# A change to a kernel

A Trainium2 kernel in raw Bass. Each change is traced through the code before it is run; then its result is given, and at the end why.

## The inputs

From the reference program:

~~~python
D_MODEL = 1024
BATCH = 1
SEQ = 256
DEPTH = 1
DEC_BATCH = 8
DEC_SEQ = 8
PAST_LEN = 2048
PAGE_SIZE = 128
N_META = 16
HEAD_DIM = 64
A_WIDTH = D_MODEL // 2
A_HEADS = A_WIDTH // HEAD_DIM
B_WIDTH = D_MODEL // 2
B_HEADS = B_WIDTH // HEAD_DIM
W_LORA = 64
A_LORA = 64
G_LORA = 128
A_PROJ = 3 * A_WIDTH + W_LORA + A_LORA + G_LORA
B_PROJ = 3 * B_WIDTH + B_HEADS
P_TOTAL = A_PROJ + B_PROJ + 2 * D_MODEL
N_GROUPS = 4
EXP_PER_GROUP = 8
N_EXPERTS = N_GROUPS * EXP_PER_GROUP
TOP_K_IN_GROUP = 2
EXPERT_FF = D_MODEL // 4
Q_BLOCK = 128
RMS_EPS = 1e-6
GN_EPS = 64e-5
NEG_INF = -1e30
kernel_name = 'rwkv7_fox_gated_hier_moe_step'
~~~

The reference program's inputs, by name, type and shape:

~~~text
x_prompt: float32 [1, 256, 1024]
x_sample: float32 [8, 8, 1024]
cache_k: float32 [1, 160, 128, 8, 64]
cache_v: float32 [1, 160, 128, 8, 64]
cache_logf: float32 [1, 160, 128, 8]
state_rwkv: float32 [1, 8, 8, 64, 64]
state_shift: float32 [1, 8, 1792]
page_table: int32 [8, 16]
meta_tokens: float32 [16, 1024]
ln1_w: float32 [1, 1024]
w_in: float32 [1, 1024, 5384]
rwkv_mu: float32 [1, 1792]
rwkv_w0: float32 [1, 512]
rwkv_w2: float32 [1, 64, 512]
rwkv_a0: float32 [1, 512]
rwkv_a2: float32 [1, 64, 512]
rwkv_g2: float32 [1, 128, 512]
rwkv_k_k: float32 [1, 512]
rwkv_k_a: float32 [1, 512]
rwkv_r_k: float32 [1, 8, 64]
rwkv_lnx_w: float32 [1, 512]
rwkv_lnx_b: float32 [1, 512]
fox_q_norm: float32 [1, 64]
fox_k_norm: float32 [1, 64]
fox_f_bias: float32 [1, 8]
proj_a: float32 [1, 512, 1024]
proj_b: float32 [1, 512, 1024]
w_out: float32 [1, 1024, 1024]
ln2_w: float32 [1, 1024]
router_grp: float32 [1, 1024, 4]
router_exp: float32 [1, 1024, 32]
exp_w1: float32 [1, 32, 1024, 256]
exp_w3: float32 [1, 32, 1024, 256]
exp_w2: float32 [1, 32, 256, 1024]
ln_f: float32 [1024]
~~~

## The kernel

This version passes the check below. Parts that the changes do not touch are left out, as marked.

~~~python
import math
import concourse.bass as bass
from concourse import mybir
from contextlib import ExitStack
DM, SEQ, NMETA, HD = 1024, 256, 16, 64
DB, DS = 8, 8
PAGE, NPAGES = 128, 16
AW = BW = DM // 2
NH = AW // HD
NPAIR = NH // 2
LORA, GL = 64, 128
AP_ = 3 * AW + 2 * LORA + GL
NG, EPG, FF = 4, 8, 256
NE = NG * EPG
LP = NMETA + SEQ
NS = DB * DS
T = LP + NS
P = 128
# ... lines 19 to 21 left out
ATILES = AP_ // P
ZC = 1 + LP + DB * (1 + DS)
# ... lines 24 to 28 left out
SLOTS, SLOT = 8, 2048
# ... lines 30 to 38 left out
        self.eng, self.sem, self.n, self.at = eng, sem, 0, 0
# ... lines 40 to 45 left out
        self.fills = [0] * SLOTS
class Space:
    def __init__(self, tensor, lo, hi):
        self.t, self.at, self.hi = tensor, lo, hi
    def __call__(self, *shape, parts=P):
        n = math.prod(shape)
        assert self.at + n <= self.hi, (self.at, n, self.hi)
        v = self.t[0:parts, self.at:self.at + n]
        self.at += n
        if len(shape) > 1:
            names = [f"d{i}" for i in range(len(shape))]
            v = v.rearrange(f"p ({' '.join(names)}) -> p {' '.join(names)}",
                            **{a: s for a, s in zip(names[1:], shape[1:])})
        return v
def bc(ap, axis, n):
    shape = list(ap.shape)
    return ap.unsqueeze(axis).broadcast_to(shape[:axis] + [n] + shape[axis:])
def build(nc, A, O):
    f32, i32 = mybir.dt.float32, mybir.dt.int32
    ALU, ACT, AX = mybir.AluOpType, mybir.ActivationFunctionType, mybir.AxisListType
    add, sub, mult, vmax, vmin = ALU.add, ALU.subtract, ALU.mult, ALU.max, ALU.min
    ctx = ExitStack()
    sems = {}
    def S(name):
        if name not in sems:
            sems[name] = nc.alloc_semaphore(name=name)
        return sems[name]
# ... lines 73 to 76 left out
    with ctx:
        NF = 53000
        arena = ctx.enter_context(nc.sbuf_tensor("arena", [P, NF], f32))
        pt_row = ctx.enter_context(nc.sbuf_tensor("pt_row", [1, DB * NPAGES], i32))
        pt_col = ctx.enter_context(nc.sbuf_tensor("pt_col", [P, 1], i32))
        bank = [ctx.enter_context(nc.psum_tensor(f"bank{i}", [P, 512], f32)) for i in range(8)]
        slot = [arena[:, i * SLOT:(i + 1) * SLOT] for i in range(SLOTS)]
        full = [S(f"slot_full{i}") for i in range(SLOTS + 7)]
        keep = Space(arena, SLOTS * SLOT, NF)
        ident = keep(P)
# ... lines 87 to 100 left out
        obT = keep(NPAIR, T)
        q_all = keep(DB, NPAIR, 2 * DS)
        knT = keep(NPAIR, NS)
        newmask = keep(DB, NH, DS, parts=DS)
        base = keep.at
# ... lines 106 to 136 left out
        A_vs = O["v_s"].rearrange("(b t) n -> b t n", t=DS)
        def page_numbers(sp, s, b):
            return [sp.value_load(pt_row[0:1, bass.ds(b * NPAGES + 4 * (s % 4) + n, 1)], min_val=0,
                                  max_val=A["ck"].shape[0] - 1) for n in range(4)]
        def load_pages(sp, s, pages):
            src = A["ck"] if s < 4 else A["cv"]
            for n in range(4):
                sp.dma_start(slot[s][:, n * BW:(n + 1) * BW],
                             src[bass.ds(pages[n], 1)].rearrange("a p n -> (a p) n")).then_inc(full[s], 16)
# ... lines 146 to 154 left out
        aslots = [6, 7, 0, 1, 2, 3, 4]
        with nc.Block("proj") as block:
# ... lines 157 to 249 left out
            def _(act):
# ... lines 251 to 259 left out
                for i, n in enumerate(ROWS):
                    act.wait_ge(S(f"x_in{i}"), 16 if i == 1 else 32)
                    nc.scalar.activation(junk[0:n, i, :], xt[0:n, i, :], ACT.Square,
                                         accum_out=ss[0:n, i:i + 1]).then_inc(S("ss_ready"), 1)
# ... lines 264 to 384 left out
            def _(dve):
# ... lines 386 to 456 left out
                for e in range(2):
                    src = qkT[e * HD:(e + 1) * HD, 0:4, LP:T].rearrange("p g (b t) -> p b g t", b=DB)
# ... lines 459 to 476 left out
        C = len(cases)
        with nc.Block("fox") as block:
# ... lines 479 to 482 left out
            def _(pool):
                ch = Chain(pool, S("fox_pool"))
                ch(nc.gpsimd.memset(fq, 0.0))
                start, per = ch.n, 6
# ... lines 487 to 532 left out
            def _(act):
                with act.Fori(0, NPAIR) as g:
                    for m, (e, i) in enumerate(cases):
                        nq, nk = NQ[i], NK[i]
                        act.wait_ge(S("fnm_ready"), g * C + m + 1)
                        nc.scalar.activation(fs[0:nq, m, 0:nk], fs[0:nq, m, 0:nk], ACT.Exp, bias=fnm[0:nq, m:m + 1],
                                             accum_out=fsum[0:nq, m:m + 1]).then_inc(S("fe_ready"), 1)
# ... lines 540 to 552 left out
            def _(dve):
                ch = Chain(dve, S("fox_dve"))
                dve.sem_inc(S("fo_sb"), 1)
                per = 3 * C
# ... lines 557 to 597 left out
        with nc.Block("rwkv_pre") as block:
# ... lines 599 to 635 left out
            def _(act):
# ... lines 637 to 643 left out
                for g in range(NPAIR):
                    act.wait_ge(S("a_ps"), g + 1)
                    nc.scalar.activation(av[:, g, :], bank[4 + g][:, 0:T], ACT.Sigmoid,
                                         bias=prm[:, A0 + g:A0 + g + 1]).then_inc(S("a_sb"), 1)
# ... lines 648 to 746 left out
        with nc.Block("rwkv_pairs") as block:
            @block.sync
            def _(sp):
                sview = A["state"].rearrange("b (g h) v k -> g b v h k", h=2)
                sp.sem_inc(S("rw_free"), 1)
                with sp.Fori(0, NPAIR) as g:
                    sp.wait_ge(S("st_ps"), g + 1)
                    for b in range(DB):
                        sp.dma_start(stin[:, b, :].rearrange("p (h k) -> p h k", h=2),
                                     sview[bass.ds(g, 1), b].rearrange("a v h k -> (a v) h k")).then_inc(S("st_in"), 16)
# ... lines 757 to 767 left out
            def _(pool):
# ... lines 769 to 771 left out
                start, per = ch.n, 15
# ... lines 773 to 933 left out
            def _(act):
                with act.Fori(0, NPAIR) as g:
# ... lines 936 to 939 left out
                    nc.scalar.activation(vtm, b3(1), ACT.Copy).then_inc(S("vtm_sb"), 1)
                    act.wait_ge(S("beT_ps"), g + 1)
                    nc.scalar.activation(betm, b3(0), ACT.Copy).then_inc(S("betm_sb"), 1)
                    act.wait_ge(S("keT_ps"), g + 1)
                    nc.scalar.activation(ketm, b3(1), ACT.Copy).then_inc(S("betm_sb"), 1)
                    act.wait_ge(S("bv_ps"), g + 1)
                    nc.scalar.activation(rr[:, :, 1], bank[2][:, 0:NT * P].rearrange("p (j h v) -> p j h v", j=NT, h=2),
                                         ACT.Copy, scale=-1.0).then_inc(S("bv_sb"), 1)
                    act.wait_ge(S("rw_free"), g + 1)
                    for n, (mt, m) in enumerate(((x2t, x2), (x1t, x1), (x2t, None))):
                        for h in range(2):
# ... lines 951 to 953 left out
                            nc.scalar.activation(mt[:, h], b3(6 + h), ACT.Copy).then_inc(S("sqt_sb"), 1)
                        if m is not None:
                            for h in range(2):
                                act.wait_ge(S("sq_ps"), g * 4 + 2 * n + h + 1)
                                nc.scalar.activation(m[:, h], b3(h), ACT.Copy).then_inc(S("sq_sb"), 1)
# ... lines 959 to 964 left out
                    nc.scalar.activation(wt, b3(1), ACT.Copy).then_inc(S("wt_sb"), 1)
                    act.wait_ge(S("ox_ps"), g + 1)
                    nc.scalar.activation(otmp, bank[4][:, 0:T], ACT.Copy).then_inc(S("ox_sb"), 1)
                    for i, (lo, hi) in enumerate(((0, 4), (4, 8), (8, 9))):
                        act.wait_ge(S("so_ps"), g * 3 + i + 1)
                        nc.scalar.activation(sout[:, lo:hi, :], bank[5 + i][0:HD, 0:(hi - lo) * P]
                                             .rearrange("p (i t) -> p i t", t=P), ACT.Copy).then_inc(S("so_sb"), 1)
# ... lines 972 to 975 left out
            def _(dve):
                ch = Chain(dve, S("pair_dve"))
                per = 12
                dve.sem_inc(S("pair_done"), 1)
                with dve.Fori(0, NPAIR) as g:
                    ch.n, ch.at = 0, g * per
                    def masked(b, dst, msk, ps, sb):
                        for h in range(2):
                            dve.wait_ge(S(ps), g * 2 + h + 1)
                            nc.vector.tensor_tensor(dst[:, h], b3(b[h]), msk, mult).then_inc(S(sb), 1)
                    def reduce_r(n, op, last=False):
                        for h in range(2):
# ... lines 988 to 991 left out
                            nc.vector.tensor_tensor(v, v, b3(4 + h).rearrange("p j (a k) -> p j a k", a=2), op)\
                                .then_inc(S("r_ready" if last else "r_step"), 1)
# ... lines 994 to 1007 left out
                    for q in range(2):
                        dve.wait_ge(S("us_ps"), g * 2 + q + 1)
                        nc.vector.tensor_tensor(us[:, 4 * q:4 * q + 4, :], bank[6 + q][:, :]
                                                .rearrange("p (b v) -> p b v", b=4),
                                                bc(rr[:, 2, 1].rearrange("p h v -> p (h v)"), 1, 4), add)\
                            .then_inc(S("us_raw"), 1)
                    dve.wait_ge(S("xm2_ready"), g + 1)
                    for c in range(NCH):
                        j, r, s = c // 8, slice(32 * (c % 8 // 2), 32 * (c % 8 // 2) + 32), c % 2
# ... lines 1017 to 1021 left out
                        for h in range(2):
                            d = slice(h * HD, (h + 1) * HD)
# ... lines 1024 to 1028 left out
                    ch(nc.vector.tensor_reduce(ut, us.rearrange("p b v -> p v b"), AX.X, add))
# ... lines 1030 to 1032 left out
                    for h in range(2):
                        d = slice(h * HD, (h + 1) * HD)
                        ch(nc.vector.tensor_copy(snew[d, 0, :], sbd[d, NCH % 2, d]))
                        ch(nc.vector.tensor_tensor(snew[d, 1:, :], s0bd[d, :, d], bc(ppend[d, NCH:], 2, HD), mult))
# ... lines 1037 to 1044 left out
                    for j, n in enumerate(ROWS):
                        c = slice(j * P, j * P + n)
                        o = nc.vector.tensor_tensor(ar[:, AL, bass.ds(g, 1), c].rearrange("p a t -> p (a t)"),
# ... lines 1048 to 1052 left out
                    assert ch.n == per, ch.n
        retire()
        low = Space(arena, base, base + ATILES * ZC)
# ... lines 1056 to 1058 left out
        with nc.Block("rwkv_post") as block:
# ... lines 1060 to 1074 left out
                nc.scalar.activation(osq, osq, ACT.Sqrt).then_inc(S("ort_ready"), 1)
            @block.vector
            def _(dve):
                ch = Chain(dve, S("post_dve"))
                for g in range(NPAIR):
                    dve.wait_ge(S("om_ps"), g + 1)
                    nc.vector.scalar_tensor_tensor(out=oo[:, g, :], in0=bank[g][:, 0:T], scalar=-1.0 / HD, in1=oT(g),
                                                   op0=mult, op1=add).then_inc(S("oc_ready"), 1)
                dve.wait_ge(S("oc_ready"), 4)
                for g in range(NPAIR):
                    dve.wait_ge(S("ov_ps"), g + 1)
                    ch(nc.vector.tensor_scalar(osq[:, g, :], bank[4 + g][:, 0:T], 1.0 / HD, GN_EPS, mult, add))
                dve.sem_inc(S("ov_ready"), 1)
                dve.wait_ge(S("ort_ready"), 1)
                ch(nc.vector.reciprocal(f4(osq), f4(osq)))
                ch(nc.vector.tensor_tensor(oo, oo, osq, mult))
                for g in range(NPAIR):
                    ch(nc.vector.tensor_scalar(oo[:, g, :], oo[:, g, :], prm[:, LNW + g:LNW + g + 1],
                                               prm[:, LNB + g:LNB + g + 1], mult, add))
                ch(nc.vector.tensor_tensor(oo, oo, bonus, add))
# ... lines 1095 to 1151 stand in the diff
                ch = Chain(pool, S("cache_pool"))
                nc.gpsimd.indirect_dma_start(lfg, None, A["clf"], bass.IndirectOffsetOnAxis(ap=pt_col[:, 0:1], axis=0))\
                    .then_inc(S("lfg_in"), 16)
# ... lines 1155 to 1184 stand in the diff
                    nc.tensor.matmul(bank[2 + q][:, :], tri_key, lfT[:, 4 * q:4 * q + 4, :].rearrange("p h n -> p (h n)"),
# ... lines 1186 to 1383 stand in the diff
        h2 = sp6(NT, DM)
        mark6 = sp6.at
# ... lines 1386 to 1392 stand in the diff
            @block.sync
            def _(sp):
                sp.dma_start(xt6[0:NMETA, 0, :], A["meta"]).then_inc(S("xr_in"), 16)
                sp.dma_start(xt6[NMETA:P, 0, :], A["xp"][0:P - NMETA, :]).then_inc(S("xr_in"), 16)
                sp.dma_start(xt6[:, 1, :], A["xp"][P - NMETA:2 * P - NMETA, :]).then_inc(S("xr_in"), 16)
                sp.dma_start(xt6[0:NMETA, 2, :], A["xp"][2 * P - NMETA:SEQ, :]).then_inc(S("xr_in"), 16)
                sp.dma_start(xt6[NMETA:ROWS[2], 2, :], A["xs"]).then_inc(S("xr_in"), 16)
                for n in range(SLOTS, WO + 4):
                    dd, part = divmod(n - SLOTS, 3)
                    sp.wait_ge(S("mg_ps"), 8 * dd + (2, 6, 8)[part])
                    sp.dma_start(slot[n % SLOTS], merge_load(n)).then_inc(full[n % SLOTS], 16)
                for j in range(QE):
                    dd, part = divmod(SLOTS + j, 3)
                    sp.wait_ge(S("mg_ps"), 8 * dd + (2, 6, 8)[part])
                    expert_load(sp, 0, 0, j)
            @block.tensor
            def _(pe):
                def have(n):
                    pe.wait_ge(full[n % SLOTS], mfills[n % SLOTS] + 16 * (n // SLOTS + 1))
                for d in range(ND):
# ... lines 1413 to 1418 left out
                    w = slot[n % SLOTS].rearrange("p (k a n) -> p k a n", k=KT, a=2)
# ... lines 1420 to 1426 left out
                    w = slot[n % SLOTS].rearrange("p (d a k n) -> p d a k n", d=2, a=2, k=4)
                    for a, src in enumerate((gate, obT)):
                        for k in range(4):
                            mm = nc.tensor.matmul(bank[b0 + 2 + a][:, 0:T], w[:, d % 2, a, k, :], src[:, k, :],
# ... lines 1431 to 1433 left out
                for k in range(KT):
# ... lines 1435 to 1437 left out
                    w = slot[n % SLOTS].rearrange("p (k n) -> p k n", k=2)
# ... lines 1439 to 1502 left out
        with nc.Block("route") as block:
            @block.sync
            def _(sp):
                sp.dma_start(lnb2, ln_row[1, :].partition_broadcast(P)).then_inc(S("ln2_in"), 16)
                sp.dma_start(wr, A["w_r"]).then_inc(S("wr_in"), 16)
# ... lines 1508 to 1524 left out
            def _(act):
                act.wait_ge(S("rz"), 1)
                for i, n in enumerate(ROWS):
                    nc.scalar.activation(jk[0:n, i, :], h2[0:n, i, :], ACT.Square,
                                         accum_out=ss[0:n, i:i + 1]).then_inc(S("ss2"), 1)
                act.wait_ge(S("ms2"), 1)
                nc.scalar.activation(rt, ms, ACT.Sqrt).then_inc(S("rt2"), 1)
                for i, n in enumerate(ROWS):
                    act.wait_ge(S("x2T_ps"), 2 * i + 2)
                    nc.scalar.activation(x2T[:, 4:8, i * P:i * P + n],
                                         bank[2 * i + 1][:, :].rearrange("p (k t) -> p k t", k=4)[:, :, 0:n],
                                         ACT.Copy).then_inc(S("x2T_b"), 1)
                act.wait_ge(S("eg_in"), 1)
                nc.scalar.activation(eg, eg, ACT.Exp).then_inc(S("eg_out"), 1)
                act.wait_ge(S("e12_in"), 1)
                nc.scalar.activation(e12, e12, ACT.Exp).then_inc(S("e12_out"), 1)
# ... lines 1541 to 1570 left out
            def _(dve):
# ... lines 1572 to 1597 left out
                def first(x, m, d, w, oh):
# ... lines 1599 to 1677 left out
        with nc.Block("moe") as block:
# ... lines 1679 to 1694 left out
            def _(pe):
# ... lines 1696 to 1709 left out
                def hidden(q):
# ... lines 1711 to 1713 left out
                    for k in range(KT):
                        part = k // 4
                        for j in range(QE):
                            s = QE * part + j
                            if k % 4 == 0:
                                pe.wait_ge(full[s], efills[s] + 16 * (q + 1))
# ... lines 1720 to 1735 left out
                def outputs(q):
# ... lines 1737 to 1745 left out
                    for half in range(2):
                        for f in range(2):
                            for j in range(QE):
                                s = 2 * QE + j
                                if half == 0 and f == 0:
                                    pe.wait_ge(full[s], efills[s] + 16 * (q + 1))
# ... lines 1752 to 1815 left out
            def _(act):
                def halves(src, dst, wait, done, v):
# ... lines 1818 to 1863 left out
            def _(dve):
# ... lines 1865 to 1872 left out
                def weigh(q):
                    e4 = slice(QE * q, QE * (q + 1))
                    v = gsel[:, q].rearrange("p i (e s) -> p i e s", e=QE)
                    vw = gselw[:, q % 2].rearrange("p i (e s) -> p i e s", e=QE)
                    if q >= 2:
                        dve.wait_ge(S("gT_ps"), q - 1)
                    ch(nc.vector.tensor_tensor(vw, v, bc(flat(wexp, e4), 3, CAP), mult))
                    dve.sem_inc(S("gw_ready"), 1)
# ... lines 1881 to 1911 left out
                for q in range(NQD):
# ... lines 1913 to 1920 left out
                    if q == OVQ - 1:
# ... lines 1922 to 1924 left out
                        before, per = ch.n, 18
# ... lines 1926 to 1932 left out
        with nc.Block("final") as block:
# ... lines 1934 to 1945 left out
            def _(act):
                for i, n in enumerate(ROWS):
                    nc.scalar.activation(jk[0:n, i, :], h2[0:n, i, :], ACT.Square,
                                         accum_out=ss[0:n, i:i + 1]).then_inc(S("ss3"), 1)
# ... lines 1950 to 1962 left out
def kernel(**inputs):
# ... lines 1964 to 2005 left out
    A, O, maps = {}, {}, {}
    for n, a in arrays.items():
        a = _np.ascontiguousarray(a)
        maps["in_" + n] = a
        A[n] = nc.dram_tensor("in_" + n, a.shape, _mybir.dt.from_np(a.dtype), kind="ExternalInput").ap()
    for n, s in outs.items():
        O[n] = nc.dram_tensor("out_" + n, s, _mybir.dt.float32, kind="ExternalOutput").ap()
    A["cn_dram"] = nc.dram_tensor("cn_dram", (NS, NH), _mybir.dt.float32, kind="Internal").ap()
# ... lines 2014 to 2022 left out
~~~

## The check

Each version is built for the chip and then run in the instruction-level simulator with its race detector on. The run must end, and the outputs must be finite and agree with the reference within bounds. A version can fail by a data race, a semaphore race, a deadlock, NaN or inf, wrong values, a read of memory that it has not written, or a refusal by the build. The simulator fills memory that was never written with NaN and refuses most reads of bytes that still belong to an earlier tile. The race detector takes semaphore waits and drains, with what follows from them, as order. Queue order serves between TensorE's matmuls and transposes, except in the row-tile case below; on another engine it does not order a compute instruction's write after an earlier compute instruction's read, whatever the distance. It also counts as data races, when nothing orders them, two engines on one PSUM bank and 32-partition quadrant, reads included; two matmuls from different row tiles of one tiling mode into one bank and quadrant; and two Pool instructions in which different Q7 cores both read or both write the same 16 partitions, the cores being counted from each operand's start partition. A wait on an engine's compute instruction covers its earlier compute instructions. Most reads of SBUF or PSUM bytes last written under another tensor's name are refused, padding included.

## Change 1, to the kernel above

~~~diff
--- before.py
+++ after.py
@@ -1095,57 +1095,66 @@
                 ch(nc.vector.tensor_tensor(gate, gate, oo, mult))
         retire()
         sp5 = Space(arena, base + ATILES * ZC + NPAIR * T, NF)
-        QC = NH * DS
-        G4 = 4 * P
         lfg = sp5(PAGE * NH)
-        lfT = sp5(NH, DB * NPAGES)
-        later = sp5(NH, DB * NPAGES)
-        rsuf = sp5(NH, DB, NPAGES)
+        rsuf = sp5(DB * NPAGES * NH + 32 - NH)
         tri_key = sp5(P)
-        kT = sp5(2, NPAIR, G4)
-        rbc = sp5(NPAGES, QC)
-        pp = sp5(NPAGES * PAGE + DS, parts=QC)
-        pT = sp5(NPAGES, QC)
-        pTn = sp5(QC, parts=DS)
-        osb = sp5(BW, parts=QC)
-        mx, nm, sums, rs, rsp = (sp5(n, parts=QC) for n in (5, 1, 5, 1, 1))
-        qcur = sp5(NPAIR * (QC + 2 * DS))
-        kcur = sp5(NPAIR, DS)
-        nmcur = sp5(QC, parts=DS)
-        vcur = sp5(BW, parts=DS)
-        assert QC == HD
-        NEW = 256
-        fills = [16 * (1 + (s in aslots)) if s < 6 else 16 for s in range(SLOTS)]
-        TURN, SC, PVS = NPAGES + 2, 5, 5
-        EVEN = TURN // 2
-        kT_sem = ("kT_even", "kT_odd")
+        kT = sp5(2 * NH, NPAGES * 32)
+        rsT = sp5(2, NPAGES * 32)
+        hsel = sp5(NPAIR, 32)
+        hs8 = sp5(NH)
+        qs = Space(arena, base, base + ATILES * ZC)(DB, 2 * NH, 32)
+        mark_pp = sp5.at
+        pp = sp5(NPAGES, PAGE)
+        pre = Space(arena, mark_pp, sp5.at)
+        lfT, later = (pre(NH, DB * NPAGES) for _ in range(2))
+        pn = sp5(DS)
+        pT = sp5(NPAGES, NH * DS)
+        pTn = sp5(NH * DS, parts=DS)
+        osb = sp5(P)
+        vnew = sp5(2, BW, parts=DS)
+        mx, nm, sums, rs = (sp5(n) for n in (5, 1, 5, 2))
+        NVX = 3
+        vslot = slot[4:8] + [sp5(SLOT) for _ in range(NVX)]
+        NV = len(vslot)
+        vfull = full[4:8] + [S(f"vx_full{i}") for i in range(NVX)]
+        valid = ident.rearrange("p (g c) -> p g c", g=NPAIR)[:, :, 0:2 * DS]
+        first_fill = [16 * (1 + (s in aslots)) if s < 6 else 16 for s in range(SLOTS)]
+        kneed = lambda b, s: first_fill[s] + 64 * (b + 1)
+        def vneed(k):
+            s = k % NV
+            return (first_fill[4 + s] if s < 4 else 0) + 64 * (k // NV + 1)
+        cache_fills = [kneed(DB - 1, s) for s in range(4)]
+        cache_fills += [vneed(max(k for k in range(4 * DB) if k % NV == s)) for s in range(4)]
+        def page_load(eng, dst, src, page, sem):
+            eng.dma_start(dst, src[bass.ds(page, 1)].rearrange("a p n -> (a p) n")).then_inc(sem, 16)
+        def page_part(s, n):
+            return s[:, n * BW:(n + 1) * BW]
         with nc.Block("cache") as block:
             @block.sync
             def _(sp):
-                def keys_of(b, after):
-                    for s in range(4):
-                        pages = page_numbers(sp, s, b)
-                        sp.wait_ge(S("kT_ps"), after * TURN + 4 * s + 4)
-                        load_pages(sp, s, pages)
-                def values_of(b):
-                    for s in range(4, SLOTS):
-                        pages = page_numbers(sp, s, b)
-                        sp.wait_ge(S("pv_ps"), (b - 1) * PVS + s - 3)
-                        load_pages(sp, s, pages)
-                    sp.wait_ge(S("pv_ps"), b * PVS)
-                sp.dma_start(vcur, A_vs[0]).then_inc(S("vcur_in"), 16)
-                keys_of(1, 0)
-                with sp.Fori(0, DB - 2) as i:
-                    keys_of(i + 2, i + 1)
-                    values_of(i + 1)
-                    sp.dma_start(vcur, A_vs[bass.ds(i + 1, 1)].rearrange("a t n -> (a t) n")).then_inc(S("vcur_in"), 16)
+                sp.dma_start(vnew[:, 0, :], A_vs[0]).then_inc(S("vnew_in0"), 16)
+                for b in range(1, DB):
+                    if b >= 2:
+                        sp.wait_ge(S("att_ps"), b - 1)
+                    sp.dma_start(vnew[:, b % 2, :], A_vs[b]).then_inc(S(f"vnew_in{b % 2}"), 16)
+                    pages = []
+                    for m in range(4):
+                        pages += [sp.value_load(pt_row[0:1, b * NPAGES + 4 * m + n:b * NPAGES + 4 * m + n + 1])
+                                  for n in range(4)]
+                        sp.wait_ge(S("kT_done"), 4 * (b - 1) + m + 1)
+                        for n in range(4):
+                            page_load(sp, page_part(slot[m], n), A["ck"], pages[4 * m + n], full[m])
+                    for m in (0, 3):
+                        k = 4 * b + m
+                        if k >= NV:
+                            sp.wait_ge(S("pv_ps"), k - NV + 1)
+                        for n in range(4):
+                            page_load(sp, page_part(vslot[k % NV], n), A["cv"], pages[4 * m + n], vfull[k % NV])
                 for n in range(4):
-                    sp.wait_ge(S("kT_ps"), (DB - 1) * TURN + 4 * n + 4)
+                    sp.wait_ge(S("kT_done"), 4 * (DB - 1) + n + 1)
                     sp.dma_start(slot[n], merge_load(n)).then_inc(full[n], 16)
-                values_of(DB - 1)
-                sp.dma_start(vcur, A_vs[DB - 1]).then_inc(S("vcur_in"), 16)
                 for n in range(4, SLOTS):
-                    sp.wait_ge(S("pv_ps"), (DB - 1) * PVS + n - 3)
+                    sp.wait_ge(S("pv_ps"), max(k for k in range(4 * DB) if k % NV == n - 4) + 1)
                     sp.dma_start(slot[n], merge_load(n)).then_inc(full[n], 16)
             @block.gpsimd
             def _(pool):
@@ -1155,30 +1164,30 @@
                 ch(nc.gpsimd.memset(tri_key, 1.0))
                 ch(nc.gpsimd.affine_select(out=tri_key, in_=tri_key, compare_op=ALU.is_gt, fill=0.0, base=0,
                                            pattern=[[-1, P]], channel_multiplier=1))
+                ch(nc.gpsimd.memset(rsuf[:, DB * NPAGES * NH:], 0.0))
                 pool.sem_inc(S("tri_ready"), 1)
-                ch(nc.gpsimd.memset(qcur, 0.0))
-                pool.wait_ge(S("rsuf_sb"), 2)
-                start, per = ch.n, 4
-                with pool.Fori(0, DB) as b:
-                    ch.n, ch.at = 0, b * per + start
-                    pool.wait_ge(S("sc_ps"), b * SC + SC)
-                    ch(nc.gpsimd.tensor_copy(qcur.rearrange("p (g c) -> p g c", g=NPAIR)[:, :, 0:2 * DS],
-                                             q_all[:, bass.ds(b, 1)].rearrange("p a g q -> p (a g) q")))
-                    ch(nc.gpsimd.tensor_copy(kcur, knT[:, :, bass.ds(b * DS, DS)]))
-                    ch(nc.gpsimd.tensor_copy(nmcur, newmask[:, bass.ds(b, 1)].rearrange("p a h q -> p (a h q)")))
-                    ch(nc.gpsimd.tensor_copy(rbc.rearrange("p n (h q) -> p n h q", h=NH),
-                                             bc(rsuf[:, :, bass.ds(b, 1), :].rearrange("p h a n -> p n (h a)"), 3, DS)))
-                    pool.sem_inc(S("cur_ready"), 1)
-                    assert ch.n == per
+                ch(nc.gpsimd.memset(qs, 0.0))
+                pool.sem_inc(S("qs_zero"), 1)
+                ch(nc.gpsimd.memset(hsel, 0.0))
+                ch(nc.gpsimd.tensor_tensor(hs8, ident[:, 0:NH], ident[:, 32:32 + NH], add))
+                for i in (2, 3):
+                    ch(nc.gpsimd.tensor_tensor(hs8, hs8, ident[:, 32 * i:32 * i + NH], add))
+                ch(nc.gpsimd.tensor_copy(hsel[:, :, 0:2 * DS].rearrange("p g (e q) -> p g e q", e=2),
+                                         bc(hs8.rearrange("p (g e) -> p g e", e=2), 3, DS)))
+                pool.sem_inc(S("hsel_ready"), 1)
             @block.tensor
             def _(pe):
-                pe.sem_inc(S("sc_ps"), SC)
                 pe.wait_ge(S("lfg_in"), 16)
                 lv = lfg.rearrange("p (k h) -> p k h", h=NH)
                 for h in range(NH):
                     mm = nc.tensor.transpose(bank[h // 4][:, (h % 4) * P:(h % 4 + 1) * P], lv[:, :, h], ident)
                     if h % 4 == 3:
                         mm.then_inc(S("lfT_ps"), 1)
+                for s in range(4):
+                    for i in range(4):
+                        mm = nc.tensor.matmul(bank[4 + s][32 * i:32 * i + 32, :], ident[:, 32 * s:32 * s + 32],
+                                              q_all.rearrange("p b g c -> p (b g c)"), start=True, stop=True)
+                    mm.then_inc(S("qs_ps"), 1)
                 pe.wait_ge(S("tri_ready"), 1)
                 pe.wait_ge(S("later_ready"), 1)
                 for q in range(2):
@@ -1186,198 +1195,194 @@
                                      start=True, stop=False)
                     nc.tensor.matmul(bank[2 + q][:, :], ones, later[:, 4 * q:4 * q + 4, :].rearrange("p h n -> p (h n)"),
                                      start=False, stop=True).then_inc(S("rsuf_ps"), 1)
-                pe.wait_ge(S("rsuf_sb"), 2)
-                def turn(b, n):
-                    if n % 4 == 0:
-                        pe.wait_ge(full[n // 4], fills[n // 4] + (b + 1) * 64)
-                    pe.wait_ge(S(kT_sem[n % 2]), b * EVEN + n // 2 + 1)
+                def scores(b):
+                    if b == 0:
+                        pe.wait_ge(S("rsuf_sb"), 2)
+                        pe.wait_ge(S("qs_sb"), 4)
+                        pe.wait_ge(S("hsel_ready"), 1)
+                    pe.wait_ge(S("kT_done"), 4 * b + 4)
+                    for t in range(4):
+                        e, d2 = divmod(t, 2)
+                        for g in range(NPAIR):
+                            j = 4 * g + 2 * e + d2
+                            for i in range(4):
+                                r = slice(32 * i, 32 * i + 32)
+                                nc.tensor.matmul(bank[i][32 * g:32 * g + 32, :], qs[r, b, j, :], kT[r, j, :],
+                                                 start=(t == 0), stop=False)
+                    pe.wait_ge(S("rsT_done"), b + 1)
                     for g in range(NPAIR):
-                        mm = nc.tensor.transpose(bank[n % 2][:, g * P:(g + 1) * P],
-                                                 slot[n // 4][:, (n % 4) * BW + g * P:(n % 4) * BW + (g + 1) * P], ident)
-                    mm.then_inc(S("kT_ps"), 1)
-                def all_scores(b, first=False):
-                    for n in range(4):
-                        turn(b, n)
-                    pe.wait_ge(S("cur_ready"), b + 1)
-                    for m in range(4):
-                        for s in kT_sem:
-                            pe.wait_ge(S(s), b * EVEN + 2 * m + 3)
-                        pe.wait_ge(S("exp_out"), b * SC + m + 1)
-                        for g in range(NPAIR):
-                            nc.tensor.matmul(bank[2 + m][0:QC, :], qcur[:, g * QC:(g + 1) * QC], kT[:, m % 2, g, :],
-                                             start=(g == 0), stop=False, skip_group_check=True)
-                            if m < 3:
-                                turn(b, 4 * m + 4 + g)
-                        for n in range(4):
-                            mm = nc.tensor.matmul(bank[2 + m][0:QC, n * P:(n + 1) * P], rbc[:, 4 * m + n, :], ident,
-                                                  start=False, stop=True, skip_group_check=True)
-                        mm.then_inc(S("sc_ps"), 1)
-                    pe.wait_ge(S("exp_out"), b * SC + 5)
-                    if not first:
-                        pe.wait_ge(S("ob_out"), b)
+                        for i in range(4):
+                            r = slice(32 * i, 32 * i + NH)
+                            mm = nc.tensor.matmul(bank[i][32 * g:32 * g + 32, :], hsel[r, g, :], rsT[r, b % 2, :],
+                                                  start=False, stop=True)
+                    mm.then_inc(S("sco_ps"), 1)
+                    if b:
+                        pe.wait_ge(S("pn_sb"), b)
+                    else:
+                        pe.wait_ge(S("o_zero"), 1)
                     for g in range(NPAIR):
-                        nc.tensor.matmul(bank[6][0:QC, NEW:NEW + DS], qcur[:, g * QC:(g + 1) * QC], kcur[:, g, :],
-                                         start=(g == 0), stop=False)
-                    nc.tensor.matmul(bank[6][0:QC, NEW:NEW + DS], nmcur, ident[0:DS, 0:DS], start=False, stop=True)\
-                        .then_inc(S("sc_ps"), 1)
+                        nc.tensor.matmul(bank[4][32 * g:32 * g + 2 * DS, 0:DS], q_all[:, b, g, :],
+                                         knT[:, g, b * DS:(b + 1) * DS], start=True, stop=False)
+                    for g in range(NPAIR):
+                        mm = nc.tensor.matmul(bank[4][32 * g:32 * g + 2 * DS, 0:DS],
+                                              newmask[:, b, 2 * g:2 * g + 2, :].rearrange("p h q -> p (h q)"),
+                                              ident[0:DS, 0:DS], start=False, stop=True)
+                    mm.then_inc(S("scn_ps"), 1)
                 def turn_probs(b):
-                    for j in range(2):
-                        pe.wait_ge(S(kT_sem[j]), b * EVEN + EVEN)
-                        pe.wait_ge(S("exp_out"), b * SC + 2 * SC)
-                        for n in range(8):
-                            o = bank[j][:, n * QC:(n + 1) * QC]
-                            i = pp[:, (8 * j + n) * P:(8 * j + n + 1) * P]
-                            if n == 0:
-                                nc.tensor.matmul(o, i, ident[0:QC, 0:QC], start=True, stop=True)
-                            else:
-                                mm = nc.tensor.transpose(o, i, ident[0:QC, 0:QC])
-                        mm.then_inc(S("kT_ps"), 1)
-                    nc.tensor.transpose(bank[6][0:DS, NEW + DS:NEW + DS + QC], pp[:, NPAGES * P:], ident[0:QC, 0:QC])\
+                    pe.wait_ge(S("exp_done"), 5 * b + 5)
+                    for n in range(NPAGES):
+                        mm = nc.tensor.matmul(bank[5 + n // 8][:, (n % 8) * NH * DS:(n % 8 + 1) * NH * DS],
+                                              pp[:, n, :], valid,
+                                              start=True, stop=True)
+                        if n % 8 == 7:
+                            mm.then_inc(S("pT_ps"), 1)
+                    nc.tensor.matmul(bank[4][0:DS, 64:64 + NH * DS], pn, valid, start=True, stop=True)\
                         .then_inc(S("pn_ps"), 1)
                 def weigh(b):
-                    for s in kT_sem:
-                        pe.wait_ge(S(s), b * EVEN + EVEN + 1)
-                    pe.wait_ge(S("pn_sb"), b + 1)
-                    pe.wait_ge(S("o_sb"), b + 1)
+                    pe.wait_ge(S("pT_sb"), 2 * b + 2)
                     for n in range(NPAGES):
-                        s = 4 + n // 4
+                        k = 4 * b + n // 4
                         if n % 4 == 0:
-                            pe.wait_ge(full[s], fills[s] + (b + 1) * 64)
-                        mm = nc.tensor.matmul(bank[7][0:QC, :], pT[:, n, :], slot[s][:, (n % 4) * BW:(n % 4 + 1) * BW],
-                                              start=(n == 0), stop=False)
+                            pe.wait_ge(vfull[k % NV], vneed(k))
+                        for g in range(NPAIR):
+                            mm = nc.tensor.matmul(bank[7][32 * g:32 * g + 2 * DS, 0:P],
+                                                  pT[:, n, 2 * DS * g:2 * DS * (g + 1)],
+                                                  page_part(vslot[k % NV], n % 4)[:, g * P:(g + 1) * P],
+                                                  start=(n == 0), stop=False)
                         if n % 4 == 3:
                             mm.then_inc(S("pv_ps"), 1)
-                    pe.wait_ge(S("vcur_in"), (b + 1) * 16)
-                    nc.tensor.matmul(bank[7][0:QC, :], pTn, vcur, start=False, stop=True).then_inc(S("pv_ps"), 1)
-                def turn_out(b, last=False):
-                    if not last:
-                        pe.wait_ge(S("pn_sb"), b + 2)
-                    pe.wait_ge(S("ob_out"), b + 1)
-                    pe.wait_ge(S("o_sb"), b + 2)
+                    pe.wait_ge(S("pn_sb"), b + 1)
+                    pe.wait_ge(S(f"vnew_in{b % 2}"), 16 * (b // 2 + 1))
                     for g in range(NPAIR):
-                        o, i = bank[6][:, g * QC:(g + 1) * QC], osb[:, g * P:(g + 1) * P]
-                        if g == 0:
-                            nc.tensor.matmul(o, i, ident[0:QC, 0:QC], start=True, stop=True)
-                        else:
-                            mm = nc.tensor.transpose(o, i, ident[0:QC, 0:QC])
-                    mm.then_inc(S("oT_ps"), 1)
-                all_scores(0, first=True)
-                turn_probs(0)
-                with pe.Fori(0, DB - 1) as i:
-                    all_scores(i + 1)
-                    weigh(i)
-                    turn_probs(i + 1)
-                    turn_out(i)
-                weigh(DB - 1)
-                turn_out(DB - 1, last=True)
+                        mm = nc.tensor.matmul(bank[7][32 * g:32 * g + 2 * DS, 0:P], pTn[:, 2 * DS * g:2 * DS * (g + 1)],
+                                              vnew[:, b % 2, g * P:(g + 1) * P], start=False, stop=True)
+                    mm.then_inc(S("att_ps"), 1)
+                def turn_out(b):
+                    pe.wait_ge(S("o_sb"), b + 1)
+                    if b:
+                        pe.wait_ge(S("ob_out"), b)
+                    nc.tensor.matmul(bank[7][:, P:P + NH * DS], osb, valid, start=True, stop=True)\
+                        .then_inc(S("oT_ps"), 1)
+                scores(0)
+                for b in range(DB):
+                    turn_probs(b)
+                    if b < DB - 1:
+                        scores(b + 1)
+                    weigh(b)
+                    turn_out(b)
             @block.scalar
             def _(act):
-                act.sem_inc(S("kT_even"), 1)
-                act.sem_inc(S("exp_out"), SC)
                 for q in range(2):
                     act.wait_ge(S("lfT_ps"), q + 1)
                     nc.scalar.activation(lfT[:, 4 * q:4 * q + 4, :], bank[q][:, :].rearrange("p (h n) -> p h n", h=4),
                                          ACT.Copy).then_inc(S("lfT_sb"), 1)
+                act.wait_ge(S("qs_zero"), 1)
+                for s in range(4):
+                    act.wait_ge(S("qs_ps"), s + 1)
+                    nc.scalar.activation(qs.rearrange("p b (g s) c -> p b g s c", s=4)[:, :, :, s, 0:2 * DS],
+                                         bank[4 + s][:, :].rearrange("p (b g c) -> p b g c", b=DB, g=NPAIR),
+                                         ACT.Copy).then_inc(S("qs_sb"), 1)
+                rv = rsuf[:, 0:DB * NPAGES * NH].rearrange("p (n h) -> p h n", h=NH)
                 for q in range(2):
                     act.wait_ge(S("rsuf_ps"), q + 1)
-                    nc.scalar.activation(rsuf[:, 4 * q:4 * q + 4].rearrange("p h b n -> p (h b n)"), bank[2 + q][:, :],
+                    nc.scalar.activation(rv[:, 4 * q:4 * q + 4, :], bank[2 + q][:, :].rearrange("p (h n) -> p h n", h=4),
                                          ACT.Copy).then_inc(S("rsuf_sb"), 1)
-                def sample(b, first=False):
-                    for n in range(0, NPAGES, 2):
-                        m = n // 4
-                        act.wait_ge(S("kT_ps"), b * TURN + n + 1)
-                        act.wait_ge(S("sc_ps"), b * SC + (SC + m - 1 if m >= 2 else m + 3))
-                        nc.scalar.activation(kT[:, m % 2, :, (n % 4) * P:(n % 4 + 1) * P],
-                                             bank[0][:, :].rearrange("p (g k) -> p g k", g=NPAIR), ACT.Copy)\
-                            .then_inc(S("kT_even"), 1)
+                for b in range(DB):
                     act.wait_ge(S("nm_ready"), b + 1)
-                    act.wait_ge(S("sums_used"), b + 1)
-                    if not first:
+                    if b:
+                        act.wait_ge(S("sums_used"), b)
                         act.wait_ge(S("pn_ps"), b)
-                    for m in range(SC):
-                        src = bank[2 + m][0:QC, :] if m < 4 else bank[6][0:QC, NEW:NEW + DS]
-                        dst = pp[:, m * G4:(m + 1) * G4] if m < 4 else pp[:, 4 * G4:]
-                        nc.scalar.activation(dst, src, ACT.Exp, bias=nm[:, 0:1], accum_out=sums[:, m:m + 1])\
-                            .then_inc(S("exp_out"), 1)
-                    act.wait_ge(S("kT_ps"), b * TURN + NPAGES + 1)
-                    if not first:
-                        act.wait_ge(S("pv_ps"), b * PVS)
-                    nc.scalar.activation(pT[:, 0:8, :].rearrange("p n c -> p (n c)"), bank[0][:, :], ACT.Copy)\
-                        .then_inc(S("kT_even"), 1)
-                sample(0, first=True)
-                with act.Fori(0, DB - 1) as i:
-                    sample(i + 1)
+                    for i in range(5):
+                        src, dst = ((bank[i][:, :].rearrange("p (n k) -> p n k", k=32), pp[:, :, 32 * i:32 * i + 32])
+                                    if i < 4 else (bank[4][:, 0:DS], pn))
+                        nc.scalar.activation(dst, src, ACT.Exp, bias=nm[:, 0:1], accum_out=sums[:, i:i + 1])\
+                            .then_inc(S("exp_done"), 1)
+                    act.wait_ge(S("pT_ps"), 2 * b + 1)
+                    nc.scalar.activation(pT[:, 0:8, :].rearrange("p n c -> p (n c)"), bank[5][:, :], ACT.Copy)\
+                        .then_inc(S("pT_sb"), 1)
+                    if b < DB - 1:
+                        for m in (1, 2):
+                            k = 4 * (b + 1) + m
+                            pages = [act.value_load(pt_row[0:1, 4 * k + n:4 * k + n + 1]) for n in range(4)]
+                            if k >= NV:
+                                act.wait_ge(S("pv_ps"), k - NV + 1)
+                            for n in range(4):
+                                page_load(act, page_part(vslot[k % NV], n), A["cv"], pages[n], vfull[k % NV])
             @block.vector
             def _(dve):
                 ch = Chain(dve, S("cache_dve"))
-                for s in ("kT_odd", "sums_used", "o_sb", "ob_out"):
-                    dve.sem_inc(S(s), 1)
+                def turn_keys(b, m):
+                    dve.wait_ge(full[m], kneed(b, m))
+                    if b and m == 0:
+                        dve.wait_ge(S("sco_ps"), b)
+                    nc.vector.transpose(kT[:, :, 128 * m:128 * m + 128].rearrange("p j (n k) -> p n j k", n=4),
+                                        slot[m].rearrange("p (n j k) -> p n j k", n=4, k=32)).then_inc(S("kT_done"), 1)
+                def turn_bias(b):
+                    src = bass.AP(rsuf.tensor, rsuf.offset + b * NPAGES * NH, [rsuf.ap[0], [NH, NPAGES], [1, 32]])
+                    nc.vector.transpose(rsT[:, b % 2, :].rearrange("p (n k) -> p n k", k=32), src)\
+                        .then_inc(S("rsT_done"), 1)
+                for m in (0, 1):
+                    turn_keys(0, m)
                 lt = later.rearrange("p h (b n) -> p (h b) n", n=NPAGES)
                 lf_ = lfT.rearrange("p h (b n) -> p (h b) n", n=NPAGES)
-                ch(nc.vector.memset(rs, 0.0))
                 ch(nc.vector.memset(lt[:, :, NPAGES - 1], 0.0))
                 dve.wait_ge(S("lfT_sb"), 2)
                 for n in range(NPAGES - 2, -1, -1):
                     ch(nc.vector.tensor_tensor(lt[:, :, n], lt[:, :, n + 1], lf_[:, :, n + 1], add))
                 dve.sem_inc(S("later_ready"), 1)
-                def softmax(b):
-                    def top(m):
-                        dve.wait_ge(S("sc_ps"), b * SC + SC + m + 1)
-                        src = bank[2 + m][0:QC, :] if m < 4 else bank[6][0:QC, NEW:NEW + DS]
-                        ch(nc.vector.tensor_reduce(mx[:, m:m + 1], src, AX.X, vmax))
-                    for n in range(1, NPAGES, 2):
-                        m = n // 4
-                        dve.wait_ge(S("kT_ps"), b * TURN + n + 1)
-                        dve.wait_ge(S("sc_ps"), b * SC + (SC + m - 1 if m >= 2 else m + 3))
-                        nc.vector.tensor_copy(kT[:, m % 2, :, (n % 4) * P:(n % 4 + 1) * P],
-                                              bank[1][:, :].rearrange("p (g k) -> p g k", g=NPAIR))\
-                            .then_inc(S("kT_odd"), 1)
-                        if n in (9, 13):
-                            top((n - 9) // 4)
-                    for m in (2, 3, 4):
-                        top(m)
-                    ch(nc.vector.tensor_reduce(nm, mx, AX.X, vmax))
-                    ch(nc.vector.tensor_scalar(nm, nm, -1.0, None, mult))
-                    dve.sem_inc(S("nm_ready"), 1)
-                    ch(nc.vector.tensor_copy(rsp, rs))
-                    dve.wait_ge(S("exp_out"), b * SC + 2 * SC)
-                    ch(nc.vector.tensor_reduce(rs, sums, AX.X, add))
-                    dve.sem_inc(S("sums_used"), 1)
-                    ch(nc.vector.reciprocal(rs, rs))
-                def scale_out(b, r):
-                    dve.wait_ge(S("pv_ps"), b * PVS + PVS)
-                    nc.vector.tensor_scalar(osb, bank[7][0:QC, :], r[:, 0:1], None, mult).then_inc(S("o_sb"), 1)
-                def probs(b):
-                    dve.wait_ge(S("kT_ps"), b * TURN + TURN)
-                    nc.vector.tensor_copy(pT[:, 8:16, :].rearrange("p n c -> p (n c)"), bank[1][:, :])\
-                        .then_inc(S("kT_odd"), 1)
-                    dve.wait_ge(S("pn_ps"), b + 1)
-                    nc.vector.tensor_copy(pTn, bank[6][0:DS, NEW + DS:NEW + DS + QC]).then_inc(S("pn_sb"), 1)
+                for m in (2, 3):
+                    turn_keys(0, m)
+                dve.wait_ge(S("qs_sb"), 4)
+                ch(nc.vector.memset(bank[4][:, 0:DS], 0.0))
+                ch(nc.vector.memset(bank[7][:, 0:P], 0.0))
+                dve.sem_inc(S("o_zero"), 1)
+                dve.wait_ge(S("rsuf_sb"), 2)
+                dve.wait_ge(S("tri_ready"), 1)
+                turn_bias(0)
+                def scale_out(b):
+                    dve.wait_ge(S("att_ps"), b + 1)
+                    nc.vector.tensor_scalar(osb, bank[7][:, 0:P], rs[:, b % 2:b % 2 + 1], None, mult)\
+                        .then_inc(S("o_sb"), 1)
                 def keep_out(b):
                     dve.wait_ge(S("oT_ps"), b + 1)
                     for e in range(2):
                         r = slice(e * HD, (e + 1) * HD)
-                        v = bank[6][r, 0:NPAIR * (QC + 2 * DS)].rearrange("p (g c) -> p g c", g=NPAIR)
-                        o = nc.vector.tensor_copy(obT[r, :, bass.ds(b * DS + LP, DS)], v[:, :, e * DS:(e + 1) * DS])
+                        o = nc.vector.tensor_copy(obT[r, :, LP + b * DS:LP + (b + 1) * DS],
+                                                  bank[7][r, P:P + NH * DS].rearrange("p (g e q) -> p g e q",
+                                                                                      g=NPAIR, e=2)[:, :, e, :])
                         if e == 0:
                             ch(o)
                     ch(o)
                     dve.sem_inc(S("ob_out"), 1)
-                SOFT, OUT = SC + 5, 2
-                n0 = ch.n
-                softmax(0)
-                probs(0)
-                assert ch.n == n0 + SOFT
-                start = ch.n
-                with dve.Fori(0, DB - 1) as i:
-                    ch.n, ch.at = 0, i * (SOFT + OUT) + start
-                    softmax(i + 1)
-                    scale_out(i, rsp)
-                    probs(i + 1)
-                    keep_out(i)
-                    assert ch.n == SOFT + OUT
-                ch.at, ch.n = (DB - 1) * (SOFT + OUT) + start, 0
-                scale_out(DB - 1, rs)
+                for b in range(DB):
+                    dve.wait_ge(S("sco_ps"), b + 1)
+                    dve.wait_ge(S("scn_ps"), b + 1)
+                    for i in range(5):
+                        ch(nc.vector.tensor_reduce(mx[:, i:i + 1], bank[i][:, :] if i < 4 else bank[4][:, 0:DS],
+                                                   AX.X, vmax))
+                    ch(nc.vector.tensor_reduce(nm, mx, AX.X, vmax))
+                    nc.vector.tensor_scalar(nm, nm, -1.0, None, mult).then_inc(S("nm_ready"), 1)
+                    if b:
+                        scale_out(b - 1)
+                    if b < DB - 1:
+                        turn_keys(b + 1, 0)
+                        turn_keys(b + 1, 1)
+                    if b:
+                        keep_out(b - 1)
+                    dve.wait_ge(S("exp_done"), 5 * b + 5)
+                    ch(nc.vector.tensor_reduce(rs[:, b % 2:b % 2 + 1], sums, AX.X, add))
+                    dve.sem_inc(S("sums_used"), 1)
+                    ch(nc.vector.reciprocal(rs[:, b % 2:b % 2 + 1], rs[:, b % 2:b % 2 + 1]))
+                    dve.wait_ge(S("pT_ps"), 2 * b + 2)
+                    nc.vector.tensor_copy(pT[:, 8:16, :].rearrange("p n c -> p (n c)"), bank[6][:, :])\
+                        .then_inc(S("pT_sb"), 1)
+                    dve.wait_ge(S("pn_ps"), b + 1)
+                    nc.vector.tensor_copy(pTn, bank[4][0:DS, 64:64 + NH * DS]).then_inc(S("pn_sb"), 1)
+                    if b < DB - 1:
+                        turn_keys(b + 1, 2)
+                        turn_keys(b + 1, 3)
+                        turn_bias(b + 1)
+                scale_out(DB - 1)
                 keep_out(DB - 1)
         retire()
         sp6 = Space(arena, base + ATILES * ZC + NPAIR * T, NF)
@@ -1386,7 +1391,7 @@
         mT = sp6(KT, T)
         xt6 = sp6(NT, DM)
         sga, sgb, tga, tgb = (sp6(2, T) for _ in range(4))
-        mfills = [fills[s] + 64 * DB for s in range(SLOTS)]
+        mfills = cache_fills
         ND = DM // P
         WO = 12
         with nc.Block("merge") as block:
~~~

### Trace

1. The diff, in order.
 - Allocation: `rsuf` becomes `(n h)` plus 24 columns, `kT` is (16, 512), and `rsT`, `hsel`, `hs8`, `pn`, `vnew` and three extra V slots are new. `qs` takes the low region, and `lfT`/`later` alias `pp`.
 - SP: unrolled loads of K, V (m=0,3) and `vnew`.
 - Pool: `rsuf` tail, `qs` and `hsel`.
 - PE: query copies to banks 4-7, scores in banks 0-3, new-token scores in bank 4, probabilities in 5/6/4, output in 7.
 - ACT: evacuations, exps, V loads m=1,2.
 - DVE: 32x32 transposes of keys and bias, maxima, sums, output.
 - Merge: `mfills = cache_fills`.

2. Space. `qs` is 8·16·32 = 4096 floats, and the low region is 14·345 = 4830. `lfT` and `later` need 2048, exactly `pp`. The new sp5 total is about 22005 floats, so `base` must be at most 53000−4830−1344−22005 = 24821. Keep starts at 16384 and part of it is left out, so the total cannot be formed; `Space` would assert on overflow.

3. Is the key layout right? `slot[m]` as (n j k) is 4·16·32 = 2048. A block transpose keeps the quadrant: token 32i+t, dim 32j+c goes to partition 32i+c, `kT[.., j, 128m+32n+t]`. `qs[32i+c, b, 4g+s]` is bank 4+s, which is `q_all[32s+c, b, g]`. With j = 4g+2e+d2, four products cover 128 dims of pair g. Columns 16:32 of `qs` come from Pool's memset, and ACT writes after `qs_zero`. The layout agrees.

4. Row tiles. Row tile i writes only bank i, column tile g only quadrant 32g. `start=(t == 0)` occurs once per bank and quadrant. As the PSUM page of the Trainium skill measures it, clearing reaches only the written quadrants of the bank, so interleaved g groups keep their sums. The bias uses rows 32i..32i+8, the same row tile into the same bank. No cross-tile pair.

5. Bias. The hand-built AP steps 8 over 16 pages and reads 32 wide. For b=7, n=15 it starts at 1016 and ends at 1048, the allocated length; Pool zeroes 1024:1048 before `tri_ready`, and DVE waits for that and `rsuf_sb` 2. Transposed row h holds head h. `hs8[p,h]` is 1 when p%32 == h, and `hsel` repeats it for q: correct heads.

6. Are rows 16..31 of each quadrant defined? Score banks receive M=32 with zero columns: 0. Banks 4 and 7 receive M=16; DVE memsets their used columns after `qs_sb` 4, and PE waits `o_zero` before `scn`. `exp` is finite there, and `valid` drops those rows. No NaN.

7. Bits in bank 4. `pn` is transposed into `[0:8, 64:128]` with start=True, clearing quadrant 0. The next `scn` group starts afresh, after `pn_sb` b. In bank 7 `turn_out` clears all quadrants, and `weigh` starts again at n=0. Data outside the outputs stay.

8. Bank 7, the tightest place: `keep_out(b-1)` reads it on DVE; may `weigh(b)` write meanwhile? `weigh(b)` waits `pT_sb` 2b+2, whose DVE increment follows `keep_out(b-1)` in that iteration. Can ACT supply both counts? ACT's next increment needs `pT_ps` 2b+3, which PE issues after `weigh(b)`. Closed. `scale_out` is met by `o_sb` before `turn_out`, and `ob_out` b precedes the next `turn_out`.

9. Chains. In `ch(nc.vector...)` the instruction exists before the call, and the printed uses follow it with dependent code, so its wait comes afterwards; the body is left out. Thus `nm` is reduced before the unchained `tensor_scalar`. Last trip: `scale_out(7)` reads `rs[:,1]`; `att_ps` 8 follows `pT_sb` 16, whose DVE copy comes after the reciprocal, and a wait covers earlier instructions. Closed.

10. WAR on the rest. `pp` at b waits `pn_ps` b, after all reads of b−1. `pT` and `pTn` for b+1 wait on PE instructions issued after `weigh(b)`. `sums` waits `sums_used` b. `nm` is rewritten after `exp_done` 5b. `kT` for b+1 is written after `sco_ps` b+1. `rsT` alternates. `osb` is rewritten after `oT_ps`, met in `keep_out`. Aliased `later` was read by PE before `sco_ps` 1, hence before the first exp.

11. Semaphore counts for V, NV=7. k=0..3 use slots 4..7 from the earlier fills; k=4 needs 64 on `vx_full0`; k=7 returns to slot 4, loaded after `pv_ps` 1, needing first+128. Middle: k=14 waits `pv_ps` 8 and needs first+192. Last: k=28..31 need first+320, and merge loads wait 29..32. `cache_fills` takes the same values. Each refill follows the consumption of the previous one, so the two issuing queues cannot mix counts; `kneed(7,s)` is first+512 as before.

12. Deadlock? Trip b=1: SP loads keys after `kT_done` 1..4, V0 at once, V3 after `pv_ps` 1. ACT loads V1, V2 in iteration 0. PE: `turn_probs(0)`, `scores(1)` (keys 1 turned in DVE iteration 0), `weigh(0)`, `turn_out(0)`, which needs `o_sb` 1 from DVE iteration 1; that needs `sco_ps` 2, already issued. SP at b=2 waits `att_ps` 1, and DVE wants keys 2 only after `scale_out(0)`, which waits the same. For b=7, SP's V3 (k=31) waits `pv_ps` 25, the first group of `weigh(6)`: reached. No cycle.

13. `vnew` slot b%2 waits `att_ps` b−1, i.e. `weigh(b-2)` done; counts 16·(b//2+1) on separate semaphores agree. `keep_out` takes (g e q) with e per partition half, matching `osb` transposed through `valid`.

14. Legality. Pool touches only SBUF; DVE and ACT read at most one PSUM tensor; PSUM writes are fp32. Three-level free patterns fit. `value_load` without bounds, and the multi-level transpose and `valid` operands, rest on builder checks that are not printed; the Trainium skill does not say.

15. No fault is established. The riskiest access is `keep_out`'s bank 7 read against the next `weigh`, closed by `pe.wait_ge(S("pT_sb"), 2 * b + 2)`. What remains is builder acceptance and unseen space; a pass is expected.

Verdict before the run: it passes the check (chance of passing: 77 in 100).

### Result

The version passed the check. It also gave the right result on a Trainium2 chip.

## Why change 1 passed

A near version failed with a data race:

~~~text
PsumBankConflict: PSUM bank conflict (core 0): PE WRITE(bank7) and the earlier DVE WRITE(bank7) both use PSUM bank 7, partitions 0-31, and nothing orders them: the earlier instruction is DVE instruction #596 and engine PE is only synchronized with DVE instructions through #595.
Prior Instruction I-5907 : DVE Memset out=[dt.float32@bank7_set:[[512, 128], [1, 128]]] mode=Const constant=0  update:S[cache_dve]++1
Current Instruction I-3896 :  PE Matmult out=[dt.float32@bank7_set:[[512, 32], [1, 512]]] in=[dt.float32@arena_set+22516:[[53000, 128], [1, 512]], dt.float32@arena_set+16480:[[53000, 128], [1, 32]]] start_tensor_calc=True stop_tensor_calc=True tile_size=(128, 32) tile_position=(0, 0) 
~~~

From that version to this one:

~~~diff
--- before.py
+++ after.py
@@ -1133,9 +1133,9 @@
             @block.sync
             def _(sp):
-                sp.dma_start(vnew[:, 0, :], A_vs[0]).then_inc(S("vnew_in"), 16)
+                sp.dma_start(vnew[:, 0, :], A_vs[0]).then_inc(S("vnew_in0"), 16)
                 for b in range(1, DB):
                     if b >= 2:
                         sp.wait_ge(S("att_ps"), b - 1)
-                    sp.dma_start(vnew[:, b % 2, :], A_vs[b]).then_inc(S("vnew_in"), 16)
+                    sp.dma_start(vnew[:, b % 2, :], A_vs[b]).then_inc(S(f"vnew_in{b % 2}"), 16)
                     pages = []
                     for m in range(4):
@@ -1253,5 +1253,5 @@
                             mm.then_inc(S("pv_ps"), 1)
                     pe.wait_ge(S("pn_sb"), b + 1)
-                    pe.wait_ge(S("vnew_in"), 16 * (b + 1))
+                    pe.wait_ge(S(f"vnew_in{b % 2}"), 16 * (b // 2 + 1))
                     for g in range(NPAIR):
                         mm = nc.tensor.matmul(bank[7][32 * g:32 * g + 2 * DS, 0:P], pTn[:, 2 * DS * g:2 * DS * (g + 1)],
@@ -1322,5 +1322,4 @@
                     nc.vector.transpose(rsT[:, b % 2, :].rearrange("p (n k) -> p n k", k=32), src)\
                         .then_inc(S("rsT_done"), 1)
-                ch(nc.vector.memset(bank[7][:, 0:P], 0.0))
                 for m in (0, 1):
                     turn_keys(0, m)
@@ -1334,6 +1333,7 @@
                 for m in (2, 3):
                     turn_keys(0, m)
-                dve.wait_ge(S("qs_sb"), 1)
+                dve.wait_ge(S("qs_sb"), 4)
                 ch(nc.vector.memset(bank[4][:, 0:DS], 0.0))
+                ch(nc.vector.memset(bank[7][:, 0:P], 0.0))
                 dve.sem_inc(S("o_zero"), 1)
                 dve.wait_ge(S("rsuf_sb"), 2)
~~~

The easiest place to break is bank 7 at the start. The four query copies with `s = 3` write `bank[4 + s]`, all four quadrants, and ACT then reads that bank. The DVE memset of `bank[7][:, 0:P]` uses the same bank. It stands after `dve.wait_ge(S("qs_sb"), 4)`: the fourth count comes from ACT's read of bank 7, which waited `qs_ps` 4, so both PE and ACT are finished there. On the other side, `pe.wait_ge(S("o_zero"), 1)` precedes every `weigh`.

The near version put that memset first on DVE, with no wait between it and the copies. The message names the DVE Memset of 128 columns of bank 7 and a PE Matmult of tile (128, 32) at (0, 0). Its stationary operand is at 16480, that is `ident` at 16384 plus 96, so `s = 3` and `i = 0`. Moving the memset alone would not have sufficed: `qs_sb` 1 covers only bank 4.

The rule is the message's, and the PSUM page of the Trainium skill agrees: two engines must be kept apart by bank and quadrant. Here the copies write all 512 columns, so the bytes overlap too. The near version on a chip: not run.

The trace in hindsight. The forecast was right. Step 6 quoted the deciding order, "DVE memsets their used columns after `qs_sb` 4, and PE waits `o_zero`", but used it only to exclude NaN; the memset was never tested against the `s = 3` copies or ACT's read of bank 7. Step 15 placed the greatest risk at `keep_out` instead, which step 8 had closed soundly. The space sum 22005 and the bound 24821 recount correctly, as do the V counts in step 11. Step 9 rested on the left-out `Chain` body, step 2 on an unprinted `base`, and step 14 on builder checks not printed; the pass settles that this kernel fits, builds and runs with its chains ordered.

To carry over. When a change adds a one-time memset of a PSUM bank that set-up matmuls also borrow, list every earlier user of that bank and check that the wait count before the memset reaches the last reader of that bank, not merely the first of the series.
